# A change to a kernel

A Trainium2 kernel in Tile for eight cores. Each change is traced through the code before it is run; then its result is given, and at the end why.

## The inputs

From the reference program:

~~~python
D_MODEL = 1024
BATCH = 1
SEQ = 512
DEPTH = 1
MLA_HEADS = 8
MLA_Q_LORA = 256
MLA_KV_LORA = 256
MLA_NOPE = 64
MLA_ROPE = 32
MLA_V = 64
ROPE_THETA = 10000.0
DIL_PAIRS = ((128, 1), (512, 4), (2048, 16))
DIL_GROUPS = 3
DIL_HEADS_PER_GROUP = 4
DIL_HEAD_DIM = 128
DIL_HEADS = DIL_GROUPS * DIL_HEADS_PER_GROUP
MEM_LEN = 256
MEM_HEADS = 4
MEM_HEAD_DIM = 128
D_FF = 2816
N_BRANCHES = 3
Q_BLOCK = 128
EPS = 1e-5
ALPHA = (2 * DEPTH) ** 0.25
BETA = (8 * DEPTH) ** -0.25
MLA_OUT = MLA_HEADS * MLA_V
DIL_OUT = DIL_HEADS_PER_GROUP * DIL_HEAD_DIM
DIL_QKV = 3 * DIL_HEADS * DIL_HEAD_DIM
MEM_OUT = MEM_HEADS * MEM_HEAD_DIM
GATE_COLS = N_BRANCHES * D_MODEL
IN_SPLITS = (MLA_Q_LORA, MLA_KV_LORA, MLA_ROPE, DIL_QKV, MEM_OUT, GATE_COLS)
IN_COLS = MLA_Q_LORA + MLA_KV_LORA + MLA_ROPE + DIL_QKV + MEM_OUT + GATE_COLS
kernel_name = "hybrid_gated_mla_dilated_mem_encoder"
_first_inputs = setup_float32
_narrow_inputs = setup_float32
~~~

The reference program's inputs, by name, type and shape, before any split over the cores:

~~~text
x: bfloat16 [1, 512, 1024]
mem: bfloat16 [1, 256, 1024]
w_in: bfloat16 [1, 1024, 8736]
mla_q_norm: bfloat16 [1, 256]
mla_kv_norm: bfloat16 [1, 256]
w_uq: bfloat16 [1, 256, 768]
w_ukv: bfloat16 [1, 256, 1024]
w_mem_kv: bfloat16 [1, 1024, 1024]
w_br_mla: bfloat16 [1, 512, 1024]
w_br_dil: bfloat16 [1, 512, 1024]
w_br_mem: bfloat16 [1, 512, 1024]
w_o: bfloat16 [1, 1024, 1024]
ffn1_w_gate: bfloat16 [1, 1024, 2816]
ffn1_w_up: bfloat16 [1, 1024, 2816]
ffn1_w_down: bfloat16 [1, 2816, 1024]
ffn2_w_gate: bfloat16 [1, 1024, 2816]
ffn2_w_up: bfloat16 [1, 1024, 2816]
ffn2_w_down: bfloat16 [1, 2816, 1024]
ln1_g: bfloat16 [1, 1024]
ln1_b: bfloat16 [1, 1024]
ln2_g: bfloat16 [1, 1024]
ln2_b: bfloat16 [1, 1024]
ln3_g: bfloat16 [1, 1024]
ln3_b: bfloat16 [1, 1024]
~~~

## The kernel

This version passes the check below. Parts that the changes do not touch are left out, as marked.

~~~python
import contextlib
import numpy as np
import ml_dtypes
import concourse.bass as bass
from concourse.replica_groups import get_hbm_peer
from concourse import mybir
BF = mybir.dt.bfloat16
F32, FR = mybir.dt.float32, mybir.dt.float32r
I32 = mybir.dt.int32
AF = mybir.ActivationFunctionType
OP = mybir.AluOpType
AX = mybir.AxisListType
GROUPS = [list(range(8))]
ALPHA = 2.0 ** 0.25
EPS = 1e-5
CORE = ("core_a", "core_b", "hbm")
def input_shard_spec():
    return {
        "ffn1_w_gate": (None, None, CORE),
        "ffn1_w_up": (None, None, CORE),
        "ffn1_w_down": (None, CORE, None),
        "ffn2_w_gate": (None, None, CORE),
        "ffn2_w_up": (None, None, CORE),
        "ffn2_w_down": (None, CORE, None),
        "w_uq": (None, None, CORE),
        "w_ukv": (None, None, CORE),
    }
def _rope():
    pos = np.arange(512, dtype=np.float32)
    inv = (1.0 / (10000.0 ** (np.arange(0, 32, 2, dtype=np.float32) / 32))).astype(np.float32)
    ang = pos[:, None] * inv[None, :]
    cos, sin = np.cos(ang).T, np.sin(ang).T
    return np.concatenate([cos, cos, -sin, sin], 0).astype(np.float32)
# ... lines 34 to 36 left out
    scale = np.float32(96.0 ** -0.5)
# ... lines 38 to 54 left out
    sl = (2.0 ** (-8.0 * np.arange(1, 13, dtype=np.float32) / 12)).reshape(3, 4)
# ... lines 56 to 60 left out
def kernel(tc, ins, outs):
    nc = tc.nc
    V, S, G, PE, SP = nc.vector, nc.scalar, nc.gpsimd, nc.tensor, nc.sync
# ... lines 64 to 71 left out
    SYNC = mybir.DependencyInfo(mybir.DependencyClass.Sync, mybir.DependencyReason.DATA)
    with contextlib.ExitStack() as es:
        W = es.enter_context(tc.sbuf_pool(name="wts", bufs=1))
        A = es.enter_context(tc.sbuf_pool(name="acts", bufs=1))
        T = es.enter_context(tc.sbuf_pool(name="tmp", bufs=2))
        P = es.enter_context(tc.psum_pool(name="ps", bufs=1))
        es.enter_context(tc.manual_schedule())
        def mmp(shape=(128, 512), dt=F32, name="mm"):
            return P.tile(list(shape), dt, name=name, tag="mm", bufs=4)
        def accp(shape=(128, 512), dt=F32, name="acc"):
            return P.tile(list(shape), dt, name=name, tag="acc", bufs=2)
        def tpp(shape=(128, 1024), dt=BF, name="tp"):
            return P.tile(list(shape), dt, name=name, tag="tp", bufs=1)
        def stp(shape=(128, 512), dt=F32, name="st"):
            return P.tile(list(shape), dt, name=name, tag="st", bufs=1)
        def mm(o, lhsT, rhs, start, stop, **k):
            return PE.matmul(o, lhsT=lhsT, rhs=rhs, start=start, stop=stop, **k)
        def evac(eng, o, i, scale=None):
            if eng == "V":
                if scale is None:
                    return V.tensor_copy(o, i)
                return V.tensor_scalar(out=o, in0=i, scalar1=scale, scalar2=None, op0=OP.mult)
            if scale is None:
                return S.copy(o, i)
            return S.activation(o, i, AF.Copy, scale=scale)
        wsrc = W.tile([128, 512], BF, name="wsrc")
        V.memset(wsrc[:], 1.0)
        epst = W.tile([128, 1], F32, name="epst")
        V.memset(epst[:], EPS)
        def preload(func):
            d = T.tile([128, 1], F32, name="preload")
            S.activation(d[:], epst[:], func)
        def warm(n, cols=512):
            ps = mmp(name="warm")
            for i in range(n):
                mm(ps[:, :cols], wsrc[:, 0:128], wsrc[:, :cols], True, True)
        hold = []
        def load(o, i, **k):
            d = SP.dma_start(out=o, in_=i, **k)
            while hold:
                tc.add_manual_dep(d.ins, hold.pop().ins.name, SYNC)
            return d
        kp = "(k p) f -> p k f"
        x_nat = W.tile([128, 4, 1024], BF, name="x_nat", tag="xw")
        xv = ins["x"][0].rearrange("(t p) d -> p t d", p=128)
        wg1 = W.tile([128, 8, 352], BF, name="wg1", tag="wg")
        wu1 = W.tile([128, 8, 352], BF, name="wu1", tag="wu")
        cst = W.tile([128, 3, 128], BF, name="cst")
# ... lines 120 to 136 left out
        def load_down(i):
            wd = W.tile([128, 3, 1024], BF, name=f"wd{i}", tag="wd")
            src = ins[f"ffn{i}_w_down"][0]
            load(wd[:, 0:2, :], src[0:256, :].rearrange("(m p) d -> p m d", p=128))
            load(wd[0:96, 2, :], src[256:352, :])
            return wd
        wd1 = load_down(1)
        eyer = W.tile([128, 128], FR, name="eyer")
        lnt = W.tile([128, 6, 8], BF, name="lnt")
        ln_nat = W.tile([48, 128], BF, name="ln_nat")
        win = ins["w_in"][0].rearrange("(k p) c -> p k c", k=8)
        wdA, wdB, wdC = ([W.tile([128, 2, 4, 128], BF, name=f"wd{s}{i}", tag=f"wd{s}{i}") for i in range(n)] for s, n in (("A", 6), ("B", 2), ("C", 4)))
# ... lines 149 to 152 left out
        def load_half(t, i, src):
            load(t[i][:, bass.ds(half, 1)].unsqueeze(3), src)
        def load_dil(t, i, *gs):
            for n, g in enumerate(gs):
                load_half(t, i + n, dilh[:, bass.ds(half, 1), :, g, bass.ds(head, 1), :])
        def wk(t, i, dt):
            return t[i][:, dt // 4, dt % 4, :]
        rs_in = [A.tile([128, 8, 8, 32], BF, name=f"rsin{h}") for h in range(2)]
        rs_out = [A.tile([128, 8, 8, 32], BF, name=f"rsout{h}") for h in range(2)]
        h1own = A.tile([128, 2, 8, 32], BF, name="h1own")
        h1all = A.tile([128, 2, 8, 8, 32], BF, name="h1all")
        CH = ((0, 32), (32, 64))
        h2own = [A.tile([128, 8, b - a], BF, name=f"h2own{a}") for a, b in CH]
        h2all = h1all
        h1flat = h1all[:].rearrange("p h r d j -> p (h r d j)")
        split = lambda t: [t[:].rearrange("p s d j -> p (s d j)")[:, 1024 * i:1024 * i + 1024].rearrange("p (s d j) -> p s d j", s=8, d=4) for i in range(2)]
        c_own = A.tile([128, 5, 64], BF, name="c_own")
        c_all = A.tile([128, 8, 5, 64], BF, name="c_all")
        g_in = [A.tile([128, 8, 3, 32], BF, name=f"g_in{c}") for c in range(2)]
        g_all = [A.tile([128, 8, 3, 32], BF, name=f"g_all{c}") for c in range(2)]
        x_in = [A.tile([128, 8, 3, 32], BF, name=f"x_in{c}") for c in range(2)]
        x_all = [A.tile([128, 8, 3, 32], BF, name=f"x_all{c}") for c in range(2)]
        for c in range(2):
            G.memset(x_in[c][:], 0.0)
        f_in = [A.tile([128, 256], BF, name=f"f_in{a}") for a, b in CH]
        f_all = [h1flat[:, 2048 * c:2048 * c + 2048].rearrange("p (r f) -> p r f", r=8) for c in range(2)]
        km_own = A.tile([128, 2, 128], BF, name="km_own")
        km_rem = A.tile([128, 2, 128], BF, name="km_rem")
        shared = [km_rem[:], *[t[:] for t in wdA + wdB + wdC]] + [t[:] for t in rs_out] + [h1all[:], c_all[:]] + [t[:] for t in g_all + x_all]
        cc = es.enter_context(tc.collective(replica_groups=GROUPS, shared_outs=shared, sems=29))
        sems = list(cc.sems)
        def xchg(o, i, acquire=None, **kw):
            sem = sems.pop(0)
            inc = cc.remote_dma_broadcast_einops(o, i, remote_sem=sem, **kw)
            cc.wait_inc(sem, inc, acquire=[o if acquire is None else acquire])
        def pair(pieces, acquire, sources):
            sem, sent = sems.pop(0), sems.pop(0)
            for arm in tc.SwitchCoreId([mybir.EngineType.Pool], n=128):
                peer = get_hbm_peer(arm.pa)
                inc = loc = 0
                for o, i in pieces(arm.logical % 2):
                    cc.remote_dma(o, i, remote_sem=sem, local_sem=sent, pid=peer.peer_pid, routing_id=peer.peer_routing_id, dma_engine_mask=peer.peer_dma_mask)
                    inc += bin(peer.peer_dma_mask).count("1")
            cc.wait_inc(sent, inc, acquire_for_writing=sources)
            cc.wait_inc(sem, inc, acquire=acquire)
        def share(ts):
            pair(lambda h: [(t[:, h], t[:, h]) for t in ts], [t[:] for t in ts], [t[:] for t in ts])
        load_dil(wdA, 0, 3, 6, 0, 1, 2)
        load_half(wdA, 5, mqh[:, bass.ds(half, 1), :, bass.ds(head, 1), :])
# ... lines 202 to 204 left out
        xT = W.tile([128, 8, 2, 8, 32], BF, name="xT", tag="xtw")
        def transpose_x(t, hs=(0, 1)):
            for h in hs:
                tp = P.tile([128, 4, 16, 8], BF, name="tpx", tag=("acc", "tp", "st", "acc")[2 * (t % 2) + h], bufs=(2, 1, 1, 2)[2 * (t % 2) + h])
                for d in range(4):
                    PE.transpose(tp[:, d], x_nat[:, t, 128 * (4 * h + d):128 * (4 * h + d) + 128], ident)
                evac("VS"[(h + t) % 2], xT[:, 4 * h:4 * h + 4, t // 2, :, 16 * (t % 2):16 * (t % 2) + 16].rearrange("p d r j -> p d j r"), tp[:])
        class Ffn:
            def __init__(f, n, rhs, wg, wu, wd, rin, rout):
                f.n, f.rhs, f.w, f.wd, f.rin, f.rout = n, rhs, (wg, wu), wd, rin, rout
                f.hT = T.tile([128, 3, 8 * n], BF, name="hT")
                f.vv = []
            def gates(f, parts=((0, 4, (0, 1, 2)), (4, 8, (0, 1, 2)))):
                f.ps = [mmp((128, 2, 8 * f.n)) for _ in range(3)]
                for d0, d1, ms in parts:
                    for m in ms:
                        k = 128 if m < 2 else 96
                        for dt in range(d0, d1):
                            mm(f.ps[m][:k, 0, :], f.w[0][:, dt, 128 * m:128 * m + k], f.rhs(dt), dt == 0, dt == 7)
                for m in range(3):
                    k = 128 if m < 2 else 96
                    th = T.tile([128, 8 * f.n], F32, name="th")
                    S.activation(th[:k], f.ps[m][:k, 0, :], AF.Tanh, scale=0.5)
                    vv = T.tile([128, 8 * f.n], F32, name="vv", bufs=3)
                    V.scalar_tensor_tensor(out=vv[:k], in0=th[:k], scalar=1.0, in1=f.ps[m][:k, 0, :], op0=OP.add, op1=OP.mult)
                    f.vv.append(vv)
            def up(f, m, act=True):
                k = 128 if m < 2 else 96
                ps = f.ps[m]
                for dt in range(8):
                    mm(ps[:k, 1, :], f.w[1][:, dt, 128 * m:128 * m + k], f.rhs(dt), dt == 0, dt == 7)
                if act:
                    f.act(m)
            def up_all(f):
                for d0 in (0, 4):
                    for m in range(3):
                        k = 128 if m < 2 else 96
                        for dt in range(d0, d0 + 4):
                            mm(f.ps[m][:k, 1, :], f.w[1][:, dt, 128 * m:128 * m + k], f.rhs(dt), dt == 0, dt == 7)
                for m in range(3):
                    f.act(m)
            def act(f, m):
                k = 128 if m < 2 else 96
                V.tensor_tensor(out=f.hT[:k, m, :], in0=f.vv[m][:k], in1=f.ps[m][:k, 1, :], op=OP.mult)
            def down(f, engs, mids={}):
                def part(ps, c, o, ms):
                    for m in ms:
                        k = 128 if m < 2 else 96
                        mm(ps[:, o, :, :], f.wd[:k, m, 128 * c:128 * c + 128], f.hT[:k, m, :], m == 0, m == 2)
                first = [mmp((128, 2, 8, f.n)) for _ in range(2)]
                for i in range(2):
                    part(first[i], 2 * i, 0, (0, 1))
# ... lines 257 to 259 left out
                for i, (e, d, n) in enumerate(zip(engs, (0, 2, 4, 6, 7), (2, 2, 2, 1, 1))):
                    ps = first[i] if i < 2 else mmp((128, n, 8, f.n))
                    for o in range(n):
                        part(ps, d + o, o, (2,) if i < 2 and o == 0 else (0, 1, 2))
                    h, d0 = d // per, d % per
                    last = evac(e, f.rin[h][:, :, d0:d0 + n, :], ps[:].rearrange("p d r j -> p r d j"), scale=0.25)
                    if d0 + n == per:
                        xchg(f.rout[h], f.rin[h], rearrange="R p S d j -> S p R d j")
                    if i in mids:
                        mids[i]()
                return last
        def rs_start(res, nd=8, pool=None):
            acc = (pool or accp)((128, nd, 32))
            mm(acc[:], eyer[:], res, True, False)
            return acc
        def rs_sum(acc, rout, start=False):
            for r in range(8):
                mm(acc[:], ident, rout[:, r], start and r == 0, r == 7)
        def rs_tree(rout, res):
            t4 = T.tile([128, 4, 8, 32], F32, name="t4", tag="sb", bufs=1)
            y = T.tile([128, 8, 32], F32, name="yt", bufs=1)
            def half(eng, d):
                for o, a, b in ((t4[:, :, d], rout[:, 0:4, d], rout[:, 4:8, d]), (t4[:, 0:2, d], t4[:, 0:2, d], t4[:, 2:4, d]), (t4[:, 0, d], t4[:, 0, d], t4[:, 1, d])):
                    eng.tensor_tensor(out=o, in0=a, in1=b, op=OP.add)
            def last():
                V.tensor_tensor(out=y[:], in0=res, in1=t4[:, 0], op=OP.add)
            return y, half, last
        class Ln:
            def __init__(f, idx, pieces=1):
                f.idx, f.n, f.np = idx, 32, 0
                f.t1 = T.tile([128, 8, 32], F32, name="ln_t1")
                f.ysq = T.tile([128, 8, 32], BF, name="ysq")
                f.ybf = T.tile([128, 8, 32], BF, name="ybf")
                f.nd = 8 // pieces
            def add(f, y, psum=True, eng=V):
                sl = slice(f.nd * f.np, f.nd * f.np + f.nd)
                f.np += 1
                f.y = y
                if psum:
                    V.tensor_copy(f.t1[:, sl], y)
                    f.y, y = f.t1[:], f.t1[:, sl]
                S.activation(f.ysq[:, sl], y, AF.Square)
                eng.tensor_copy(f.ybf[:, sl], y)
            def stats(f):
                f.st = stp((128, 2, f.n))
                for k, src in enumerate((f.ybf, f.ysq)):
                    for dt in range(8):
                        mm(f.st[:, k, :], ones_d, src[:, dt, :], dt == 0, dt == 7)
            def finish(f, outv):
                f.part1()
                f.part2()
                f.scale()
                return f.shift(outv)
            def part1(f, pool=False):
                n = f.n
                var = T.tile([128, n], F32, name="var")
                musq = T.tile([128, n], F32, name="musq")
                f.rstd = T.tile([128, n], F32, name="rstd")
                if not pool:
                    S.activation(musq[:], f.st[:, 0, :], AF.Square)
                    V.tensor_tensor(out=f.t1[:], in0=f.y, in1=f.bc(f.st[:, 0, :]), op=OP.subtract)
                    V.scalar_tensor_tensor(out=var[:], in0=f.st[:, 1, :], scalar=EPS, in1=musq[:], op0=OP.add, op1=OP.subtract)
                    S.activation(f.rstd[:], var[:], AF.Sqrt)
                    V.tensor_tensor(out=f.t1[:], in0=f.t1[:], in1=f.gb(0), op=OP.mult)
                    return
                mean = T.tile([128, n], F32, name="meansb")
                V.tensor_copy(mean[:], f.st[:, 0, :])
                V.tensor_tensor(out=musq[:], in0=mean[:], in1=mean[:], op=OP.mult)
                halves = ((V, slice(0, 4)), (G, slice(4, 8)))
                for eng, sl in halves:
                    eng.tensor_tensor(out=f.t1[:, sl], in0=f.y[:, sl], in1=f.bc(mean[:])[:, sl], op=OP.subtract)
                V.scalar_tensor_tensor(out=var[:], in0=f.st[:, 1, :], scalar=EPS, in1=musq[:], op0=OP.add, op1=OP.subtract)
                S.activation(f.rstd[:], var[:], AF.Sqrt)
                for eng, sl in halves:
                    eng.tensor_tensor(out=f.t1[:, sl], in0=f.t1[:, sl], in1=f.gb(0)[:, sl], op=OP.mult)
            def part2(f):
                V.reciprocal(f.rstd[:], f.rstd[:])
            def bc(f, a):
                return a.unsqueeze(1).to_broadcast([128, 8, f.n])
            def gb(f, k):
                return lnt[:, 2 * f.idx + k, :].unsqueeze(2).to_broadcast([128, 8, f.n])
            def scale(f, sl=slice(0, 8), eng=V):
                eng.tensor_tensor(out=f.t1[:, sl], in0=f.t1[:, sl], in1=f.bc(f.rstd[:])[:, sl], op=OP.mult)
            def shift(f, outv, sl=slice(0, 8), eng=V):
                return eng.tensor_tensor(out=outv, in0=f.t1[:, sl], in1=f.gb(1)[:, sl], op=OP.add)
            def copy32(f, out32):
                G.tensor_tensor(out=f.t1[:], in0=f.t1[:], in1=f.gb(1), op=OP.add)
                G.tensor_scalar(out=out32, in0=f.t1[:], scalar1=ALPHA, scalar2=None, op0=OP.mult)
        class LnTok:
            def __init__(f):
                f.ysq = T.tile([128, 8, 32], BF, name="ysq")
                f.ybf = T.tile([128, 8, 32], BF, name="ybf")
                f.tp = tpp((128, 2, 128))
                f.st = stp((128, 2, 32))
                f.stt = T.tile([128, 2, 32], F32, name="stt")
            def add(f, d0, ys):
                nd = ys[0].shape[1]
                n = len(ys)
                for i in range(n):
                    sl = slice(d0 + nd * i, d0 + nd * i + nd)
                    V.tensor_copy(f.ybf[:, sl], ys[i][:])
                    S.activation(f.ysq[:, sl], ys[i][:], AF.Square)
            def stats(f):
                for k, src in enumerate((f.ybf, f.ysq)):
                    for dt in range(8):
                        mm(f.st[:, k, :], ones_d, src[:, dt, :], dt == 0, dt == 7)
                for dt in range(8):
                    q, e = dt // 2, dt % 2
                    PE.transpose(f.tp[32 * q:32 * q + 32, e, :], f.ybf[:, dt, :], ident)
            def part1(f):
                nv = T.tile([128, 1], F32, name="nvar")
                f.rstd = T.tile([128, 1], F32, name="rstd1")
                f.t1 = T.tile([128, 256], F32, name="ln_t1")
                V.transpose(out=f.stt[:].rearrange("p k t -> p (k t)"), in_=f.st[:].rearrange("p k t -> p (k t)"))
                m = f.stt[:, 0, 0:1]
                V.scalar_tensor_tensor(out=nv[:], in0=m, scalar=m, in1=f.stt[:, 1, 0:1], op0=OP.mult, op1=OP.subtract)
                S.activation(f.rstd[:], nv[:], AF.Sqrt, bias=epst[:], scale=-1.0)
                V.scalar_tensor_tensor(out=f.t1[:], in0=f.tp[:].rearrange("p a b -> p (a b)"), scalar=m, in1=gbt[:, 0, :], op0=OP.subtract, op1=OP.mult)
                V.reciprocal(f.rstd[:], f.rstd[:])
            def store(f, c, q0, nq):
                ps = slice(32 * q0, 32 * (q0 + nq))
                i = V.scalar_tensor_tensor(out=f_in[c][ps], in0=f.t1[ps], scalar=f.rstd[ps, 0:1], in1=gbt[ps, 1, :], op0=OP.mult, op1=OP.add)
                f.send(c, q0, nq)
                return i
            def send(f, c, q0, nq):
                ps = slice(32 * q0, 32 * (q0 + nq))
                xchg(f_all[c][ps], f_in[c][ps], repeat="R t f -> S t R f")
            def out(f, c, q0, nq):
                load(ov[c, q0:q0 + nq], f_all[c][32 * q0:32 * (q0 + nq)])
        ov = out[0].rearrange("(h j r) (q d) -> h q j r d", h=2, r=8, q=4)
        gbt = W.tile([128, 2, 256], BF, name="gbt")
        h1f = A.tile([128, 8, 64], FR, name="h1f")
        h2f = [A.tile([128, 8, b - a], FR, name=f"h2f{a}") for a, b in CH]
        xoT = A.tile([128, 8, 64], FR, name="xoT")
        warm(5)
        for h in range(2):
            transpose_x(0, (h,))
            transpose_x(1, (h,))
        fA = Ffn(32, lambda dt: xT[:, dt, 0], wg1, wu1, wd1, [rs_in[0][:]], [rs_out[0][:]])
        fA.gates(((0, 4, (0, 1)), (4, 8, (0, 1)), (0, 8, (2,))))
        fA.up_all()
# ... lines 401 to 407 left out
        for h in range(2):
            V.tensor_scalar(out=xoT[:, :, 32 * h:32 * h + 32], in0=xT[:, :, h, bass.ds(pid_v, 1), :].rearrange("p d r j -> p d (r j)"), scalar1=ALPHA, scalar2=None, op0=OP.mult)
        fB = Ffn(32, lambda dt: xT[:, dt, 1], wg1, wu1, wd1, [rs_in[1][:]], [rs_out[1][:]])
        fB.gates()
        preload(AF.Sqrt)
        accA = accp((128, 8, 32))
        rs_sum(accA, rs_out[0][:], True)
        yA = T.tile([128, 8, 32], F32, name="yt", bufs=1)
        V.tensor_tensor(out=yA[:], in0=xoT[:, :, 0:32], in1=accA[:], op=OP.add)
        lnA = Ln(0)
        lnA.add(yA[:], psum=False)
        tp = tpp((128, 48))
        PE.transpose(tp[:], ln_nat[:], ident[0:48, 0:48])
# ... lines 421 to 426 left out
        lnA.part2()
        lnA.scale()
        fB.up(2)
        h1A = lnA.shift(h1own[:, 0])
        xchg(h1all[:, 0], h1own[:, 0], repeat="R p d j -> S p R d j")
        lnA.copy32(h1f[:, :, 0:32])
        rsB = fB.down("SVSVS")
        accB = rs_start(xoT[:, :, 32:64])
        cng = W.tile([128, 4], BF, name="cng")
        load(cng[:, 0:2], ins["mla_q_norm"][0].rearrange("(k p) -> p k", p=128), allow_slow_non_contiguous=True)
        load(cng[:, 2:4], ins["mla_kv_norm"][0].rearrange("(k p) -> p k", p=128), allow_slow_non_contiguous=True)
        kcs = W.tile([128, 64], F32, name="kcs")
        load(kcs[64:128, :], kown_d[bass.ds(pid, 1), :, :])
        lm = W.tile([128, 64], F32, name="lm")
        load(lm[64:128, :], lmat_d[64:128, :])
        mem_nat = A.tile([128, 1024], BF, name="mem_nat")
        load(mem_nat[:], ins["mem"][0][bass.ds(half * 128, 128), :])
        wc = W.tile([128, 8, 576], BF, name="wc", tag="cw")
# ... lines 445 to 448 left out
        tqs = W.tile([128, 512], F32, name="tqs")
        wgt = W.tile([128, 8, 384], BF, name="wgt")
# ... lines 451 to 455 left out
        h1sel = A.tile([128, 2, 8, 2, 2, 32], BF, name="h1sel", tag="hs")
        qT = A.tile([128, 4, 2, 2, 64], BF, name="qT")
        kT = A.tile([128, 2, 2, 2, 2, 32], BF, name="kT")
        kv0T = A.tile([128, 2, 2, 256], BF, name="kv0T")
        v0 = A.tile([128, 4, 128], BF, name="v0")
        v12 = A.tile([128, 2, 2, 128], BF, name="v12")
        def select(hf):
            hv = h1all[:, hf].rearrange("p (u s b) d j -> p u s b d j", u=2, s=2)
            for u in range(2):
                V.tensor_copy(h1sel[:, :, :, hf, u, :], hv[:, u, bass.ds(half_v, 1), :, :, :].rearrange("p s b d j -> p (s b) d j"))
        def proj_kv0(hf, eng):
            pk = mmp((128, 2, 256))
            for k in range(2):
                for dt in range(8):
                    mm(pk[:, k, :], wk(wdA, k, dt), h1all[:, hf, :, dt, :], dt == 0, dt == 7)
            evac(eng, kv0T[:, :, hf, :], pk[:])
        def proj_q(hf, pq, q):
            for dt in range(8):
                mm(pq[:, q, :], wk(wdA, 2 + q, dt), h1sel[:, :, dt, hf].rearrange("p b u j -> p b (u j)"), dt == 0, dt == 7)
        def evac_q(hf, pq, eng):
            evac(eng, qT[:, :, hf], pq[:].rearrange("p q (b f) -> p q b f", b=2), scale=128.0 ** -0.5)
        def proj_k(hf, eng):
            pk = mmp((128, 2, 128))
            for g in range(2):
                for dt in range(8):
                    mm(pk[:, g, :], wk(wdB, g, dt), h1sel[:, :, dt, hf].rearrange("p b u j -> p b (u j)"), dt == 0, dt == 7)
            evac(eng, kT[:, :, :, hf].rearrange("p q b u j -> p q b (u j)"), pk[:].rearrange("p q (b f) -> p q b f", b=2))
        def gate_mm(pg, hf, b, d0):
            for dt in range(d0, d0 + 4):
                mm(pg[:], wgt[:, dt, 128 * b:128 * b + 128], h1all[:, hf, :, dt, :], dt == 0, dt == 7)
        def gate_act(pg, hf, b):
            return lambda: S.activation(g_in[hf][:, :, b, :], pg[:], AF.Tanh, scale=0.5)
        def proj_gate(hf, b):
            pg = mmp((128, 8, 32))
            gate_mm(pg, hf, b, 0)
            gate_mm(pg, hf, b, 4)
            return gate_act(pg, hf, b)
        def send_g(hf):
            f = lambda t: t[:].rearrange("p s b j -> p s (b j)")
            xchg(f(g_all[hf]), f(g_in[hf]), rearrange="R p S f -> S p R f", acquire=g_all[hf][:])
        select(0)
        proj_kv0(0, "S")
        pq = mmp((128, 4, 128))
        proj_q(0, pq, 0)
        rs_sum(accB, rs_out[1][:])
        lnB = Ln(0)
        lnB.add(accB[:])
        proj_q(0, pq, 1)
        proj_q(0, pq, 2)
        lnB.stats()
        h1B = lnB.finish(h1own[:, 1])
        proj_q(0, pq, 3)
        evac_q(0, pq, "S")
        proj_k(0, "S")
        xchg(h1all[:, 1], h1own[:, 1], repeat="R p d j -> S p R d j")
        G.tensor_copy(wc[:, :, 544:560], wc[:, :, 528:544])
        G.tensor_copy(wc[:, :, 560:576], wc[:, :, 512:528])
# ... lines 513 to 515 left out
        memT = A.tile([128, 8, 128], BF, name="memT")
        for h in range(2):
            tp = P.tile([128, 4, 128], BF, name="tpm", tag="mm", bufs=4)
            for d in range(4):
                PE.transpose(tp[:, d, :], mem_nat[:, 128 * (4 * h + d):128 * (4 * h + d) + 128], ident)
            evac("SV"[h], memT[:, 4 * h:4 * h + 4, :], tp[:])
        pg1 = mmp((128, 8, 32))
        gate_mm(pg1, 0, 1, 0)
        pc = stp((128, 5, 64))
        for t in range(5):
            k = 128 if t < 4 else 64
            o = pc[:, t, :] if t < 4 else pc[64:128, t, :]
            for dt in range(8):
                mm(o, wc[:, dt, 128 * t:128 * t + k], h1own[:, :, dt, :], dt == 0, dt == 7)
        c32 = A.tile([128, 4, 64], F32, name="c32")
        csq = A.tile([128, 4, 64], BF, name="csq")
        S.activation(csq[:], pc[:, 0:4, :], AF.Square)
        kt = A.tile([128, 64], F32, name="kt")
        V.tensor_tensor(out=kt[64:128, :], in0=pc[64:128, 4, :], in1=kcs[64:128, :], op=OP.mult)
        V.tensor_tensor(out=c32[:], in0=pc[:, 0:4, :], in1=cng[:].unsqueeze(2).to_broadcast([128, 4, 64]), op=OP.mult)
        pg0 = mmp((128, 8, 32))
        gate_mm(pg0, 0, 0, 0)
        pst = mmp((128, 3, 64))
        for q in range(2):
            for t in range(2):
                mm(pst[:, q, :], ones_c, csq[:, 2 * q + t, :], t == 0, t == 1)
        mm(pst[64:128, 2, :], lm[64:128, :], kt[64:128, :], True, True)
        gate_mm(pg0, 0, 0, 4)
        ga = [gate_act(pg0, 0, 0)]
        crs = A.tile([128, 128], F32, name="crs")
        S.activation(crs[:].rearrange("p (q j) -> p q j", q=2), pst[:, 0:2, :], AF.Sqrt, bias=epst[:])
        S.copy(c_own[64:128, 4, :], pst[64:128, 2, :])
        xchg(c_all[64:128, :, 4, :], c_own[64:128, 4, :], repeat="R p j -> S p R j")
        V.reciprocal(crs[:], crs[:])
        for q in range(2):
            cd = V.tensor_tensor(out=c_own[:, 2 * q:2 * q + 2, :], in0=c32[:, 2 * q:2 * q + 2, :],
                                 in1=crs[:, 64 * q:64 * q + 64].unsqueeze(1).to_broadcast([128, 2, 64]), op=OP.mult)
        xchg(c_all[:, :, 0:4, :], c_own[:, 0:4, :], repeat="R p t j -> S p R t j")
        hold.append(h1B)
        wuq = W.tile([128, 2, 128], BF, name="wuq")
        load(wuq[:, :, 0:96], ins["w_uq"][0].rearrange("(k p) c -> p k c", p=128))
        wukv = W.tile([128, 2, 128], BF, name="wukv")
# ... lines 558 to 560 left out
        slp = W.tile([128, 4], F32, name="slp")
        load(slp[:], slopes_d[bass.ds(pid, 1), :, :])
        dists = W.tile([128, 1152], BF, name="dists")
        load(dists[:], dist_d[bass.ds(half, 1), :, :])
        wbd = [W.tile([128, 4, 1024], BF, name="wbdil", tag="xtw"), W.tile([128, 4, 1024], BF, name="wbmem", tag="cw")]
        load(wbd[0][:], ins["w_br_dil"][0].rearrange("(h p) c -> p h c", p=128))
        wbm = W.tile([128, 4, 1024], BF, name="wbm", tag="xw")
        wbmv = ins["w_br_mla"][0].rearrange("(h p) c -> p h c", p=128)
        gate_mm(pg1, 0, 1, 4)
        ga += [gate_act(pg1, 0, 1), proj_gate(0, 2)]
        preload(AF.Tanh)
        for g in ga:
            g()
        send_g(0)
        select(1)
        proj_kv0(1, "S")
        G.tensor_copy(wuq[:, :, 96:112], wuq[:, :, 80:96])
        G.tensor_copy(wuq[:, :, 112:128], wuq[:, :, 64:80])
        ps = mmp((128, 2, 128))
        for dt in range(8):
            mm(ps[:, 0, :], wk(wdC, 2, dt), memT[:, dt, :], dt == 0, dt == 7)
        for dt in range(8):
            mm(ps[:, 1, :], memT[:, dt, :], wk(wdC, 3, dt), dt == 0, dt == 7)
        km = evac("S", km_own[:], ps[:])
        pair(lambda h: [(km_rem[:], km_own[:])], [km_rem[:]], [km_own[:]])
        hold.append(km)
        load(wbd[1][:], ins["w_br_mem"][0].rearrange("(h p) c -> p h c", p=128))
        load(wbm[:, 0:2, :], wbmv[:, 0:2, :])
        wo = [None] * 4 + [W.tile([128, 1024], BF, name=f"wo{k}") for k in range(4, 8)]
        for k in range(4, 8):
            load(wo[k][:], ins["w_o"][0][128 * k:128 * k + 128, :])
        qx = A.tile([128, 512], FR, name="qx")
        kx = A.tile([128, 512], FR, name="kx")
        vx = A.tile([128, 4, 2, 64], BF, name="vx")
        ps = mmp()
        for k in range(2):
            mm(ps[:], wuq[:, k, :], c_all[:, :, k, :], k == 0, k == 1)
        rj = lambda t, c: t[:].rearrange("p (r c j) -> p r c j", r=8, c=2)[:, :, c]
        for c in range(2):
            V.tensor_tensor(out=qx[:, 256 * c:256 * c + 256].rearrange("p (r j) -> p r j", r=8), in0=rj(ps, c), in1=rj(tqs, c), op=OP.mult)
        ps = mmp()
        for k in range(2):
            mm(ps[0:64, :], wukv[:, k, 0:64], c_all[:, :, 2 + k, :], k == 0, k == 1)
        S.copy(kx[0:64, :], ps[0:64, :])
        V.tensor_copy(kx[64:128, :].rearrange("p (r j) -> p r j", r=8), c_all[64:128, :, 4, :])
        ps = mmp((128, 4, 64))
        for t in range(4):
            for e in range(2):
# ... lines 609 to 612 left out
        bias = A.tile([128, 1152], F32, name="bias")
        class Mla:
            def __init__(f, c, t):
                f.c, f.t = c, t
            def s1(f):
                f.ps = mmp()
                mm(f.ps[:], qx[:, 256 * f.c + 128 * f.t:256 * f.c + 128 * f.t + 128], kx[:], True, True)
            def s2(f):
                nm = T.tile([128, 1], F32, name="nm")
                V.tensor_reduce(out=nm[:], in_=f.ps[:], axis=AX.X, op=OP.max, negate=True)
                f.pr = T.tile([128, 512], BF, name="pr", bufs=3)
                f.den = T.tile([128, 1], F32, name="den", bufs=3)
                S.activation(f.pr[:], f.ps[:], AF.Exp, bias=nm[:], accum_out=f.den[:])
            def s4(f, eng="V"):
                rd = T.tile([128, 1], F32, name="rd")
                V.reciprocal(rd[:], f.den[:])
                if eng == "S":
                    S.activation(f.pr[:], f.pr[:], AF.Copy, scale=rd[:])
                else:
                    V.tensor_scalar(out=f.pr[:], in0=f.pr[:], scalar1=rd[:], scalar2=None, op0=OP.mult)
            def s5(f, eng="S"):
                tp = tpx((128, 4, 128))
                for k in range(4):
                    PE.transpose(tp[:, k, :], f.pr[:, 128 * k:128 * k + 128], ident)
                f.pT = T.tile([128, 4, 128], BF, name="pT")
                evac(eng, f.pT[:], tp[:])
            def s7(f):
                po = accp((128, 128))
                for k in range(4):
                    mm(po[:], vx[:, k].rearrange("p e c -> p (e c)"), f.pT[:, k, :], k == 0, k == 3)
                f.last = S.activation(x_in[f.c][:, 4 * f.t:4 * f.t + 4, 2, :], po[:].rearrange("p (r j) -> p r j", r=4), AF.Copy, scale=slp[:, 3:4])
        class Dil:
            def __init__(f, c):
                f.c = c
            def s1(f):
                c = f.c
                f.ps0, f.ps1 = mmp(), mmp()
                q = lambda g: qT[:, g, c].rearrange("p b f -> p (b f)")
                mm(f.ps0[:], q(0), kv0T[:, 0].rearrange("p h f -> p (h f)"), True, True)
                for g in range(2):
                    for b in range(2):
                        mm(f.ps1[64 * b:64 * b + 64, 128 * g:128 * g + 128], qT[:, 1 + g, c, b], kT[:, g, b].rearrange("p h u j -> p (h u j)"), True, True)
            def s1m(f):
                for i, t in enumerate((km_own, km_rem)):
                    mm(f.ps1[:, 256 + 128 * i:384 + 128 * i], qT[:, 3, f.c].rearrange("p b f -> p (b f)"), t[:, 0, :], True, True)
            def s2(f):
                c = f.c
                sb = T.tile([128, 768], F32, name="sb", bufs=1)
                mx = T.tile([128, 4], F32, name="mx")
                nx = T.tile([128, 1], F32, name="nx")
                V.tensor_tensor_reduce(out=sb[:, 0:512], in0=f.ps0[:], in1=bias[:, 256 * (1 - c):256 * (1 - c) + 512], scale=1.0, scalar=-3.0e38, op0=OP.add, op1=OP.max, accum_out=mx[:, 0:1])
                gk = lambda a: a.rearrange("p (g k) -> p g k", g=2)
                V.tensor_tensor_reduce(out=gk(sb[:, 512:768]), in0=gk(f.ps1[:, 0:256]), in1=gk(bias[:, 768:1152])[:, :, 64 * (1 - c):64 * (1 - c) + 128], scale=1.0, scalar=mx[:, 0:1], op0=OP.add, op1=OP.max, accum_out=mx[:, 1:2])
                V.tensor_scalar(out=nx[:], in0=mx[:, 1:2], scalar1=-1.0, scalar2=None, op0=OP.mult)
                f.pr = T.tile([128, 1024], BF, name="prd")
                f.den = T.tile([128, 2], F32, name="dend")
                S.activation(f.pr[:, 0:768], sb[:], AF.Exp, bias=nx[:], accum_out=f.den[:, 0:1])
            def s2m(f):
                nxm = T.tile([128, 1], F32, name="nxm")
                V.tensor_reduce(out=nxm[:], in_=f.ps1[:, 256:512], axis=AX.X, op=OP.max, negate=True)
                S.activation(f.pr[:, 768:1024], f.ps1[:, 256:512], AF.Exp, bias=nxm[:], accum_out=f.den[:, 1:2])
            def s4(f, i=0):
                sl = (slice(0, 768), slice(768, 1024))[i]
                rd = T.tile([128, 1], F32, name="rdd")
                V.reciprocal(rd[:], f.den[:, i:i + 1])
                V.tensor_scalar(out=f.pr[:, sl], in0=f.pr[:, sl], scalar1=rd[:], scalar2=None, op0=OP.mult)
            def s5(f):
                tp = tpx((128, 6, 128))
                for k in range(6):
                    PE.transpose(tp[:, k, :], f.pr[:, 128 * k:128 * k + 128], ident)
                f.pT = T.tile([128, 6, 128], BF, name="pTd")
                evac("V", f.pT[:], tp[:])
            def s5m(f):
                tp = tpx((128, 2, 128))
                for k in range(2):
                    PE.transpose(tp[:, k, :], f.pr[:, 768 + 128 * k:896 + 128 * k], ident)
                f.pTm = T.tile([128, 2, 128], BF, name="pTm")
                evac("S", f.pTm[:], tp[:])
            def s7(f):
                po = accp((128, 2, 2, 2, 32))
                dil = po[:, 0].rearrange("p b u j -> p b (u j)")
                for k in range(4):
                    mm(po[:, 0], v0[:, k, :], f.pT[:, k, :], k == 0, False)
                for b in range(2):
                    for k in range(2):
                        mm(dil[:, b], v12[:, b, k, :], f.pT[:, 4 + k, 64 * b:64 * b + 64], False, b == 1 and k == 1)
                for k in range(2):
                    mm(po[:, 1], (km_own, km_rem)[k][:, 1, :], f.pTm[:, k, :], k == 0, k == 1)
                xv = x_in[f.c][:].rearrange("p (u s b) x j -> p u s b x j", u=2, s=2)
                for x in range(2):
                    f.last = evac("V", xv[:, :, bass.ds(half_v, 1), :, x, :].rearrange("p u s b j -> p (u s) b j"), po[:, x].rearrange("p b u j -> p u b j"), scale=0.5)
        def send_x(c):
            f = lambda t: t[:].rearrange("p s x j -> p s (x j)")
            xchg(f(x_all[c]), f(x_in[c]), rearrange="R p S f -> S p R f", acquire=x_all[c][:])
        def fill_gate(b):
            proj_gate(1, b)()
            if b == 2:
                send_g(1)
        pqs = []
        def fill_q(q):
            if q == 0:
                pqs.append(mmp((128, 4, 128)))
            proj_q(1, pqs[0], q)
            if q == 3:
                evac_q(1, pqs[0], "S")
        def fill_k():
            proj_k(1, "V")
            tp = mmp((128, 4, 128), BF)
            for k in range(4):
                PE.transpose(tp[:, k, :], kv0T[:, 1, k // 2, 128 * (k % 2):128 * (k % 2) + 128], ident)
            evac("V", v0[:], tp[:])
        def fill_v12():
            pv = []
            for b in range(2):
                pv.append(accp((128, 2, 128)))
                for dt in range(8):
                    for g in range(2):
                        mm(pv[b][:, g, :], h1sel[:, b, dt].rearrange("p h u j -> p (h u j)"), wk(wdC, g, dt), dt == 0 and g == 0, dt == 7 and g == 1)
            return lambda: [evac("V", v12[:, b], pv[b][:]) for b in range(2)]
        def fill_bias(c, eng):
            for g, (lo, hi) in enumerate((((256, 768), (832, 960), (1024, 1152)), ((0, 256), (768, 832), (960, 1024)))[c]):
                if eng is S:
                    S.activation(bias[:, lo:hi], dists[:, lo:hi], AF.Copy, scale=slp[:, g:g + 1])
                else:
                    eng.tensor_scalar(out=bias[:, lo:hi], in0=dists[:, lo:hi], scalar1=slp[:, g:g + 1], scalar2=None, op0=OP.mult)
        tpi = [0]
        def tpx(shape):
            tpi[0] += 1
            return P.tile(list(shape), BF, name="tpa", tag=("tp", "st")[tpi[0] % 2], bufs=1)
        fill_bias(0, S)
        fill_bias(1, G)
        gy = [A.tile([128, 2, 8, 32], F32, name=f"gy{c}", tag=("hs", f"gy{c}")[c]) for c in range(2)]
        ym = [T.tile([128, 8, 32], F32, name="ym", bufs=1) for c in range(2)]
        mrg = [A.tile([128, 8, 32], BF, name=f"mrg{c}") for c in range(2)]
        asel = [A.tile([128, 4, 2, 32], BF, name=f"asel{c}") for c in range(2)]
        msel = [A.tile([128, 4, 32], BF, name=f"msel{c}") for c in range(2)]
        def pick(c):
            G.tensor_copy(asel[c][:], x_all[c][:].rearrange("p (h s) x j -> p h s x j", s=2)[:, :, bass.ds(srcs_g, 1), 0:2, :].rearrange("p h s x j -> p h (s x) j"))
            mv = x_all[c][:, :, 2, :].rearrange("p (h e) j -> p h e j", e=2)
            G.tensor_tensor(out=msel[c][:], in0=mv[:, :, 0, :], in1=mv[:, :, 1, :], op=OP.add)
        def branch(w, src, pool):
            ps = pool((128, 8, 32))
            for c in range(8):
                for h in range(4):
                    mm(ps[:, c, :], w[:, h, 128 * c:128 * c + 128], src[:, h], h == 0, h == 3)
            return ps
        def branches(c, pools):
            return [branch(w, src, p) for w, src, p in zip((wbd[0], wbd[1], wbm), (asel[c][:, :, 0], asel[c][:, :, 1], msel[c]), pools)]
        def gating(c, ps):
            gv = g_all[c][:].rearrange("p r k j -> p (r k) j").rearrange("p (b d) j -> p b d j", b=3)
            y = gy[c]
            gated = lambda o, b, p: V.scalar_tensor_tensor(out=o, in0=gv[:, b], scalar=1.0, in1=p[:], op0=OP.add, op1=OP.mult)
            gated(y[:, 0], 1, ps[0])
            yield
            gated(y[:, 1], 2, ps[1])
            yield
            eng = (G, V)[c]
            eng.tensor_tensor(out=y[:, 0], in0=y[:, 0], in1=y[:, 1], op=OP.add)
            gated(ym[c][:], 0, ps[2])
            eng.tensor_tensor(out=mrg[c][:], in0=y[:, 0], in1=ym[c][:], op=OP.add)
            yield
        def w_out(c, acc, d0, n):
            for dt in range(n):
                for ct in range(8):
                    mm(acc[:, dt, :], wo[ct][:, 128 * (d0 + dt):128 * (d0 + dt) + 128], mrg[c][:, ct], False, dt == n - 1 and ct == 7)
        MA0, MA1, DA, MB0, DB, MB1 = Mla(0, 0), Mla(0, 1), Dil(0), Mla(1, 0), Dil(1), Mla(1, 1)
        def start(it):
            it.s1()
            it.s2()
        fill_k()
        start(MA0)
        start(MA1)
# ... lines 785 to 797 left out
        DA.s5()
        MA0.s7()
        MA1.s7()
        DA.s4(1)
        MB0.s1()
        fill_q(2)
        DA.s5m()
        DA.s7()
        send_x(0)
        pick(0)
        hold.append(DA.last)
        load(wbm[:, 2:4, :], wbmv[:, 2:4, :])
        for k, tag in enumerate(("wdA0", "wdA1", "wdB0", "wdB1")):
            wo[k] = W.tile([128, 1024], BF, name=f"wo{k}", tag=tag)
            load(wo[k][:], ins["w_o"][0][128 * k:128 * k + 128, :])
        fill_q(3)
        MB0.s2()
        fill_gate(0)
        DB.s1()
        DB.s1m()
        MB1.s1()
        MB0.s4("S")
        DB.s2()
        DB.s2m()
        MB1.s2()
        bA = [branch(wbd[0], asel[0][:, :, 0], mmp), branch(wbd[1], asel[0][:, :, 1], accp)]
        MB0.s5()
        DB.s4()
        DB.s4(1)
        fill_gate(1)
        MB1.s4()
        DB.s5()
        gA = gating(0, bA)
        next(gA)
        bA.append(branch(wbm, msel[0], mmp))
        DB.s5m()
        next(gA)
        MB0.s7()
        MB1.s5()
        next(gA)
        DB.s7()
        fill_gate(2)
        MB1.s7()
        acc2 = [rs_start(h1f[:, 4 * h:4 * h + 4, 0:32], 4, mmp) for h in range(2)]
        wg2 = W.tile([128, 8, 352], BF, name="wg2", tag="wg")
        wu2 = W.tile([128, 8, 352], BF, name="wu2", tag="wu")
        wg2v = ins["ffn2_w_gate"][0].rearrange(kp, k=8)
        load(wg2[:, 0:4, :], wg2v[:, 0:4, :])
        hold.append(MB1.last)
        load(wg2[:, 4:8, :], wg2v[:, 4:8, :])
        send_x(1)
        pick(1)
        preload(AF.Sqrt)
        l2 = [Ln(1, 2), Ln(1)]
        for h in range(2):
            w_out(0, acc2[h], 4 * h, 4)
            l2[0].add(acc2[h][:])
        warm(1)
        l2[0].stats()
        acc21 = rs_start(h1f[:, :, 32:64])
        bB = branches(1, (mmp, mmp, accp))
        l2[0].part1(True)
        l2[0].part2()
        for d0, d1 in ((0, 2), (2, 4), (4, 8)):
            sl = slice(d0, d1)
            l2[0].scale(sl)
            h2A = l2[0].shift(h2own[0][:, sl], sl)
            xchg(h2all[:, 0, :, sl], h2own[0][:, sl], repeat="R p d j -> S p R d j")
        hold.append(h2A)
        load(wu2[:], ins["ffn2_w_up"][0].rearrange(kp, k=8))
        wd2 = load_down(2)
        for k, nm in enumerate(("ln3_g", "ln3_b")):
            for q in range(4):
                load(gbt[32 * q:32 * q + 32, k, :], ins[nm][0][256 * q:256 * q + 256].unsqueeze(0).to_broadcast([32, 256]))
        l2[0].copy32(h2f[0][:])
        preload(AF.Tanh)
        for _ in gating(1, bB):
            pass
        F = [Ffn(32, lambda dt, c=c: h2all[:, c, :, dt, :], wg2, wu2, wd2,
                 [rs_in[0][:]] if c == 0 else split(rs_in[1]), [rs_out[0][:]] if c == 0 else split(rs_out[1])) for c in range(2)]
        o30 = A.tile([128, 8, 32], BF, name="o30")
        F[0].gates([(a, b, (0, 1, 2)) for a, b in ((0, 2), (2, 4), (4, 8))])
        w_out(1, acc21, 0, 8)
        preload(AF.Sqrt)
        l2[1].add(acc21[:])
        F[0].up(0)
        l2[1].stats()
        l2[1].part1()
        preload(AF.Tanh)
        F[0].up(1)
        l2[1].part2()
        l2[1].scale()
        F[0].up(2)
        l2[1].shift(h2own[1][:])
        xchg(h2all[:, 1], h2own[1][:], repeat="R p d j -> S p R d j")
        l2[1].copy32(h2f[1][:])
        F[0].down("VSVVS")
        F[1].gates()
        preload(AF.Sqrt)
        y, half, last = rs_tree(rs_out[0][:], h2f[0][:])
        half(G, slice(4, 8))
        half(V, slice(0, 4))
        F[1].up(0)
        F[1].up(1)
        last()
        n0 = Ln(2)
        n0.add(y[:], psum=False, eng=G)
        F[1].up(2)
        F[1].down("SSSSS", {-1: lambda: (n0.stats(), n0.part1()), 0: n0.part2, 1: lambda: (n0.scale(), n0.shift(o30[:]))})
        accs = [[rs_start(h2f[1][:, 0:4], 4)], [rs_start(h2f[1][:, 4 + 2 * i:6 + 2 * i], 2, (accp, mmp)[i]) for i in range(2)]]
        n1 = LnTok()
        tp = mmp((128, 2, 128), BF)
        for dt in range(8):
            PE.transpose(tp[32 * (dt // 2):32 * (dt // 2) + 32, dt % 2, :], o30[:, dt, :], ident)
        V.tensor_copy(f_in[0][:], tp[:].rearrange("p a b -> p (a b)"))
        n1.send(0, 0, 4)
        for h in range(2):
            nd = 4 // len(accs[h])
            for i, a in enumerate(accs[h]):
                rs_sum(a, F[1].rout[h][:, :, nd * i:nd * i + nd])
            n1.add(4 * h, accs[h])
        n1.stats()
        n1.part1()
# ... lines 921 to 928 left out
~~~

## The check

Each version is built for the chip and then run in the instruction-level simulator with its race detector on. The run must end, and the outputs must be finite and agree with the reference within bounds. A version can fail by a data race, a semaphore race, a deadlock, NaN or inf, wrong values, a read of memory that it has not written, or a refusal by the build. The simulator fills memory that was never written with NaN and refuses most reads of bytes that still belong to an earlier tile. Tile gives a tile its slot at its first write; tiles of one tag take their slots in the order in which the code first writes them, while other ready work may be reordered; a deadlock over slots is found when the kernel is built. The race detector takes semaphore waits and drains, with what follows from them, as order. Queue order serves between TensorE's matmuls and transposes, except in the row-tile case below; on another engine it does not order a compute instruction's write after an earlier compute instruction's read, whatever the distance. It also counts as data races, when nothing orders them, two engines on one PSUM bank and 32-partition quadrant, reads included; two matmuls from different row tiles of one tiling mode into one bank and quadrant; and two Pool instructions in which different Q7 cores both read or both write the same 16 partitions, the cores being counted from each operand's start partition. A wait on an engine's compute instruction covers its earlier compute instructions. Most reads of SBUF or PSUM bytes last written under another tensor's name are refused, padding included.

## Change 1, to the kernel above

~~~diff
--- before.py
+++ after.py
@@ -179,7 +179,7 @@
         km_own = A.tile([128, 2, 128], BF, name="km_own")
         km_rem = A.tile([128, 2, 128], BF, name="km_rem")
         shared = [km_rem[:], *[t[:] for t in wdA + wdB + wdC]] + [t[:] for t in rs_out] + [h1all[:], c_all[:]] + [t[:] for t in g_all + x_all]
-        cc = es.enter_context(tc.collective(replica_groups=GROUPS, shared_outs=shared, sems=29))
+        cc = es.enter_context(tc.collective(replica_groups=GROUPS, shared_outs=shared, sems=30))
         sems = list(cc.sems)
         def xchg(o, i, acquire=None, **kw):
             sem = sems.pop(0)
@@ -490,9 +490,9 @@
             gate_mm(pg, hf, b, 0)
             gate_mm(pg, hf, b, 4)
             return gate_act(pg, hf, b)
-        def send_g(hf):
-            f = lambda t: t[:].rearrange("p s b j -> p s (b j)")
-            xchg(f(g_all[hf]), f(g_in[hf]), rearrange="R p S f -> S p R f", acquire=g_all[hf][:])
+        def send_g(hf, b0=0, b1=3):
+            sl = slice(b0, b1)
+            xchg(g_all[hf][:, :, sl], g_in[hf][:, :, sl], rearrange="R p S b j -> S p R b j")
         select(0)
         proj_kv0(0, "S")
         pq = mmp((128, 4, 128))
@@ -636,11 +636,15 @@
                     PE.transpose(tp[:, k, :], f.pr[:, 128 * k:128 * k + 128], ident)
                 f.pT = T.tile([128, 4, 128], BF, name="pT")
                 evac(eng, f.pT[:], tp[:])
-            def s7(f):
+            def s7(f, eng="S"):
                 po = accp((128, 128))
                 for k in range(4):
                     mm(po[:], vx[:, k].rearrange("p e c -> p (e c)"), f.pT[:, k, :], k == 0, k == 3)
-                f.last = S.activation(x_in[f.c][:, 4 * f.t:4 * f.t + 4, 2, :], po[:].rearrange("p (r j) -> p r j", r=4), AF.Copy, scale=slp[:, 3:4])
+                o, i = x_in[f.c][:, 4 * f.t:4 * f.t + 4, 2, :], po[:].rearrange("p (r j) -> p r j", r=4)
+                if eng == "S":
+                    f.last = S.activation(o, i, AF.Copy, scale=slp[:, 3:4])
+                else:
+                    f.last = V.tensor_scalar(out=o, in0=i, scalar1=slp[:, 3:4], scalar2=None, op0=OP.mult)
         class Dil:
             def __init__(f, c):
                 f.c = c
@@ -706,8 +710,6 @@
             xchg(f(x_all[c]), f(x_in[c]), rearrange="R p S f -> S p R f", acquire=x_all[c][:])
         def fill_gate(b):
             proj_gate(1, b)()
-            if b == 2:
-                send_g(1)
         pqs = []
         def fill_q(q):
             if q == 0:
@@ -769,7 +771,8 @@
             eng = (G, V)[c]
             eng.tensor_tensor(out=y[:, 0], in0=y[:, 0], in1=y[:, 1], op=OP.add)
             gated(ym[c][:], 0, ps[2])
-            eng.tensor_tensor(out=mrg[c][:], in0=y[:, 0], in1=ym[c][:], op=OP.add)
+            yield
+            V.tensor_tensor(out=mrg[c][:], in0=y[:, 0], in1=ym[c][:], op=OP.add)
             yield
         def w_out(c, acc, d0, n):
             for dt in range(n):
@@ -812,7 +815,7 @@
             load(wo[k][:], ins["w_o"][0][128 * k:128 * k + 128, :])
         fill_q(3)
         MB0.s2()
-        fill_gate(0)
+        fill_gate(1)
         DB.s1()
         DB.s1m()
         MB1.s1()
@@ -824,7 +827,8 @@
         MB0.s5()
         DB.s4()
         DB.s4(1)
-        fill_gate(1)
+        fill_gate(2)
+        send_g(1, 1, 3)
         MB1.s4()
         DB.s5()
         gA = gating(0, bA)
@@ -835,9 +839,10 @@
         MB0.s7()
         MB1.s5()
         next(gA)
+        preload(AF.Sqrt)
         DB.s7()
-        fill_gate(2)
-        MB1.s7()
+        next(gA)
+        MB1.s7("V")
         acc2 = [rs_start(h1f[:, 4 * h:4 * h + 4, 0:32], 4, mmp) for h in range(2)]
         wg2 = W.tile([128, 8, 352], BF, name="wg2", tag="wg")
         wu2 = W.tile([128, 8, 352], BF, name="wu2", tag="wu")
@@ -847,15 +852,16 @@
         load(wg2[:, 4:8, :], wg2v[:, 4:8, :])
         send_x(1)
         pick(1)
-        preload(AF.Sqrt)
         l2 = [Ln(1, 2), Ln(1)]
         for h in range(2):
             w_out(0, acc2[h], 4 * h, 4)
             l2[0].add(acc2[h][:])
-        warm(1)
         l2[0].stats()
         acc21 = rs_start(h1f[:, :, 32:64])
         bB = branches(1, (mmp, mmp, accp))
+        pg2 = mmp((128, 8, 32))
+        gate_mm(pg2, 1, 0, 0)
+        gate_mm(pg2, 1, 0, 4)
         l2[0].part1(True)
         l2[0].part2()
         for d0, d1 in ((0, 2), (2, 4), (4, 8)):
@@ -871,12 +877,17 @@
                 load(gbt[32 * q:32 * q + 32, k, :], ins[nm][0][256 * q:256 * q + 256].unsqueeze(0).to_broadcast([32, 256]))
         l2[0].copy32(h2f[0][:])
         preload(AF.Tanh)
-        for _ in gating(1, bB):
-            pass
+        gate_act(pg2, 1, 0)()
+        send_g(1, 0, 1)
+        gB = gating(1, bB)
+        next(gB)
+        next(gB)
         F = [Ffn(32, lambda dt, c=c: h2all[:, c, :, dt, :], wg2, wu2, wd2,
                  [rs_in[0][:]] if c == 0 else split(rs_in[1]), [rs_out[0][:]] if c == 0 else split(rs_out[1])) for c in range(2)]
         o30 = A.tile([128, 8, 32], BF, name="o30")
         F[0].gates([(a, b, (0, 1, 2)) for a, b in ((0, 2), (2, 4), (4, 8))])
+        for _ in gB:
+            pass
         w_out(1, acc21, 0, 8)
         preload(AF.Sqrt)
         l2[1].add(acc21[:])
~~~

### Trace

1. Hunks in order.
   - `sems=29` becomes 30.
   - `send_g` gains `b0, b1`, slices the third axis of `g_all`/`g_in`, and drops the `(b j)` merge and explicit `acquire`.
   - `Mla.s7` gains a Vector path writing `x_in[c][:, 4t:4t+4, 2, :]` from an `acc` PSUM tile.
   - `fill_gate` no longer sends.
   - `gating` gains a yield, and its last add goes to `V`.
   - The gate fills become 1, then 2 with `send_g(1, 1, 3)`.
   - `preload(AF.Sqrt)` moves up, a fourth `next(gA)` appears, `MB1.s7("V")` is used, and `warm(1)` goes.
   - `pg2` (tag `mm`) reads `h1all[:, 1]` and `wgt` after `bB`; `gate_act(pg2, 1, 0)` and `send_g(1, 0, 1)` follow.
   - `gating(1, bB)` is spread around `F[0].gates`.

2. Semaphores. Each `xchg` pops one. Before, `g_all` used two exchanges (hf 0 and 1); now three: full for 0, blocks 1:3 and block 0:1 for 1. The change is +1, matching 29 to 30. Each exchange keeps its own semaphore, so increments of two exchanges cannot meet one wait.

3. `send_g` shapes. `g_in[1][:, :, 1:3]` is [128, 8, 2, 32], matching `"R p S b j -> S p R b j"`; block 0 is [128, 8, 1, 32]. The rank equals that of the exchange `"R p S d j -> S p R d j"` of `rs_in`. Within each S, elements are contiguous: 192, 128 or 64 bytes. The default `acquire` is `o`, exactly the received slice. Senders' R maps to axis 1 as before.

4. Does the split by `b` match what `gating` reads? The view is `"p r k j -> p (r k) j"` then `(b d)`, so branch 1 covers flat blocks 8 to 15, and flat block 3r+k. Block 9 is r=3, k=0; block 12 is r=4, k=0; block 15 is r=5, k=0. Thus even the first `gated(y[:, 0], 1, ps[0])` needs the late k=0 pieces. In the code, `send_g(1, 0, 1)` stands before `gB = gating(1, bB)` and its wait acquires those bytes, so all three blocks are in before the first read. The mismatch therefore costs time only.

5. Are the `g_in[1]` bytes written before each send? `fill_gate(1)` and `fill_gate(2)` precede `send_g(1, 1, 3)`; `gate_act(pg2, 1, 0)()` precedes `send_g(1, 0, 1)`. The later write of block 0 touches bytes disjoint from those the first send reads.

6. `h2all = h1all`: can a peer's h2 overwrite `h1all[:, 1]` while `pg2` is still reading it? The first three h2 exchanges write `h2all[:, 0, :, sl]`, the other half. The half-1 writer is `xchg(h2all[:, 1], h2own[1][:])`. On a peer that follows `l2[1]`, fed by `acc21`, fed by `w_out(1, ...)` reading `mrg[1]`, fed by `gating(1)`, whose reads cover every sender's block k=0. This core's block k=0 leaves only after `gate_act(pg2)`, which waits for both `gate_mm(pg2, ...)` halves. So reader, ScalarE, send, peer wait, peer Vector chain and peer send form one semaphore chain. It replaces the former chain through `MB1.s7`. Within this core, the acquire of `h2all[:, 1]` also comes after the reads in code order.

7. Is `wgt` still intact at `pg2`? It is declared with its own default tag, and `wg2` uses tag `"wg"`. Among the printed tiles no other has that tag. Its load lies in left-out lines, but earlier gates already read it.

8. Rotation of `mm` (four slots). From `MB0.s1`, with `pqs` allocated earlier: MB0.ps, gate 1, DB.ps0, DB.ps1, MB1.ps, bA0, gate 2, bA2, acc2[0], acc2[1], bB0, bB1, pg2, then three F[0] tiles.
   - acc2[0] follows MB1.ps, read by `MB1.s2()`.
   - acc2[1] follows bA0, read at the first `next(gA)`.
   - bB0 follows gate 2, read by its Tanh.
   - bB1 follows bA2, read at the third `next(gA)`, before it in code.
   - pg2 follows acc2[0], whose only reader outside PE is the `tensor_copy` in `Ln.add`; Square then reads `f.t1`.
   - F[0] tiles follow acc2[1], bB0 and bB1; the last two are read by the two `next(gB)`, placed before `F[0].gates`.
   No slot waits for a reader placed after its new writer.

9. Tag `acc` (two slots): DB.po, MB1.po, acc21, bB2. bB2 is read in `for _ in gB`, after `F[0].gates`, and nothing in between takes an `acc` slot. `w_out(1, acc21, ...)` comes after the loop, so `mrg[1]` is written first. No cycle appears.

10. Generator counts. `gating` now yields four times: y0; y1; sum and `ym`; `mrg`. `gA` gets four `next` calls, the fourth before `w_out(0, ...)`, so `mrg[0]` is written. `gB` gets two plus the loop, which runs the sum, `ym` and `mrg`. `ym` has one slot for two tiles: `ym[1]` is first written long after the `mrg[0]` add, and both are on Vector with Tile's release between them. For c=0 the add of y on Pool then Vector's `mrg` read crosses engines; Tile tracks that dependency.

11. `MB1.s7("V")`: `tensor_scalar` with one PSUM fp32 tensor, a [128, 1] fp32 SBUF scalar and bf16 SBUF output. The Trainium skill allows Vector to read PSUM and to take a per-partition scalar; only one tensor input is PSUM. Both `po` and `x_in` start at partition 0. `f.last` is set in both arms, as `hold.append(MB1.last)` needs. The write is disjoint from DB.s7's x indices 0 and 1, and precedes `send_x(1)`.

12. Sqrt preload and Tanh. The moved `preload` only writes a scratch tile from `epst`. After it, ScalarE runs Square, Sqrt, then `preload(AF.Tanh)` and `gate_act`. Table placement follows the actual activations, so values do not depend on the move. Removing `warm(1)` drops a tile no one reads and no wait that data depended on.

13. Could Pool's blocking waits form a cross-core cycle? Every core has the same order: `send_x(1)`, three h2 pieces, `copy32`, `send_g(1, 0, 1)`. Each send needs only earlier exchanges and local work on PE, Vector, ScalarE or Pool; `pg2` needs none of the later ones. All cores can progress.

14. Weighing. No step leads to a failure. The riskiest new access is the late read of `h1all[:, 1]` under the h2 alias; it is closed by `send_g(1, 0, 1)` carrying the result of that read into every peer's `gating(1)`. What remains open is the builder's handling of the unmerged sliced exchange. The forecast is a pass.

Verdict before the run: it passes the check (chance of passing: 84 in 100).

### Result

The version passed the check.

## Why change 1 passed

A near version deadlocked:

~~~text
concourse.bass_interp.DeadlockException: Deadlock detected!
Tile mm_3257 (needed by I-3262, InstMatmult from kernel.py::88) is waiting for a slot of tag 'mm' (without tag= or offset=, a tile's tag is its name) of pool 'ps' (bufs=4); all of that tag's slots are held by mm_3100, mm_3133, mm_3255, mm_3256.
If the tiles on a line above must be live at the same time, raise bufs= for their tag or give some of them another tag.
Core 0, ins I-3263, InstMatmult from kernel.py::88 deadlocked waiting for instruction I-3262, InstMatmult from kernel.py::88 to start in instruction I-3263
[cut]
~~~

From that version to this one:

~~~diff
--- before.py
+++ after.py
@@ -180,5 +180,5 @@
         km_rem = A.tile([128, 2, 128], BF, name="km_rem")
         shared = [km_rem[:], *[t[:] for t in wdA + wdB + wdC]] + [t[:] for t in rs_out] + [h1all[:], c_all[:]] + [t[:] for t in g_all + x_all]
-        cc = es.enter_context(tc.collective(replica_groups=GROUPS, shared_outs=shared, sems=29))
+        cc = es.enter_context(tc.collective(replica_groups=GROUPS, shared_outs=shared, sems=30))
         sems = list(cc.sems)
         def xchg(o, i, acquire=None, **kw):
@@ -491,7 +491,7 @@
             gate_mm(pg, hf, b, 4)
             return gate_act(pg, hf, b)
-        def send_g(hf):
-            f = lambda t: t[:].rearrange("p s b j -> p s (b j)")
-            xchg(f(g_all[hf]), f(g_in[hf]), rearrange="R p S f -> S p R f", acquire=g_all[hf][:])
+        def send_g(hf, b0=0, b1=3):
+            sl = slice(b0, b1)
+            xchg(g_all[hf][:, :, sl], g_in[hf][:, :, sl], rearrange="R p S b j -> S p R b j")
         select(0)
         proj_kv0(0, "S")
@@ -816,5 +816,5 @@
         fill_q(3)
         MB0.s2()
-        fill_gate(0)
+        fill_gate(1)
         DB.s1()
         DB.s1m()
@@ -828,5 +828,6 @@
         DB.s4()
         DB.s4(1)
-        fill_gate(1)
+        fill_gate(2)
+        send_g(1, 1, 3)
         MB1.s4()
         DB.s5()
@@ -860,6 +861,6 @@
         bB = branches(1, (mmp, mmp, accp))
         pg2 = mmp((128, 8, 32))
-        gate_mm(pg2, 1, 2, 0)
-        gate_mm(pg2, 1, 2, 4)
+        gate_mm(pg2, 1, 0, 0)
+        gate_mm(pg2, 1, 0, 4)
         l2[0].part1(True)
         l2[0].part2()
@@ -877,11 +878,14 @@
         l2[0].copy32(h2f[0][:])
         preload(AF.Tanh)
-        gate_act(pg2, 1, 2)()
-        send_g(1)
+        gate_act(pg2, 1, 0)()
+        send_g(1, 0, 1)
+        gB = gating(1, bB)
+        next(gB)
+        next(gB)
         F = [Ffn(32, lambda dt, c=c: h2all[:, c, :, dt, :], wg2, wu2, wd2,
                  [rs_in[0][:]] if c == 0 else split(rs_in[1]), [rs_out[0][:]] if c == 0 else split(rs_out[1])) for c in range(2)]
         o30 = A.tile([128, 8, 32], BF, name="o30")
         F[0].gates([(a, b, (0, 1, 2)) for a, b in ((0, 2), (2, 4), (4, 8))])
-        for _ in gating(1, bB):
+        for _ in gB:
             pass
         w_out(1, acc21, 0, 8)
~~~

The tightest place is tag `mm`, with `bufs=4`, at `F[0].gates`, which takes three new tiles. Before it, `acc2[1]`, `bB[0]`, `bB[1]` and `pg2` are the last four tiles of the tag. `acc2[1]` is freed by the copy in `l2[0].add`, and `pg2` by `gate_act(pg2, 1, 0)()`. That leaves one slot short unless a `bB` tile is released too. The two `next(gB)` calls run `gated(y[:, 0], 1, ps[0])` and `gated(y[:, 1], 2, ps[1])`, the only readers of those tiles, ahead of `F[0].gates`.

The near version kept `for _ in gating(1, bB)` whole behind `F[0].gates`. Its message fits: `mm_3257` waits while `mm_3100`, `mm_3133`, `mm_3255` and `mm_3256` hold the tag. The numbers agree with the code: the 33 from `mm_3100` to `mm_3133` are one `branch` tile and its 32 matmuls, and after the three gate tiles 3255 to 3257 and two matmuls for each of the first two, `I-3262` is the first matmul of the third. So the two `bB` tiles and the first two gate tiles hold the tag, and the third gate tile waits for a reader written after it. Tile's rule, as the check states it, is that tiles of one tag get slots in the order of first writes. `bB[2]` may stay unread because it is an `acc` tile.

The late `h1all[:, 1]` read is held by its gate block reaching every peer's `gating(1, bB)` before `h2all[:, 1]` is sent.

On a chip. No chip run of this version is shown, and a pass in the simulator leaves that open.

The trace in hindsight. The forecast was right. Step 8 decided it: `bB0` and `bB1` "are read by the two `next(gB)`, placed before `F[0].gates`". Step 6 closed the alias risk.

Step 8 also says "F[0] tiles follow acc2[1], bB0 and bB1". Under that strict rotation the near version would stop at its second gate tile; its message, with `mm_3255` and `mm_3256` already holding slots, shows the third stopping, the first two using the slots of `acc2[1]` and `pg2`.

Step 6's "replaces the former chain through `MB1.s7`" is misleading: the kernel before the change already had a chain of this form, through the `send_g(1)` in `fill_gate(2)`, and did not need `MB1.s7` for it.

Step 13's "Pool's blocking waits" are not the `cc.wait_inc` calls themselves: `cc.wait_inc` by default executes nothing, and later accesses to the acquired buffers wait, those on Pool such as `pick` included.

Step 7 leaned on left-out lines for the `wgt` load. The pass settles the doubt about the unmerged sliced exchange.

To carry over. Under `tc.manual_schedule()`, as here, when PSUM readers are moved across a block that allocates several tiles of the same tag, count the tiles still unread at that point plus the new ones against `bufs`, and check that enough readers are written before the block.
